# A change to a kernel

A Trainium2 kernel in raw Bass. Each change is traced through the code before it is run; then its result is given, and at the end why.

## The inputs

From the reference program:

~~~python
D_MODEL = 1024
BATCH = 1
SEQ = 1024
DEPTH = 1
D_MIX = D_MODEL
D_ATTN = D_MIX // 2
D_POOL = D_MIX - D_ATTN
HEAD_DIM = 64
N_Q_HEADS = D_ATTN // HEAD_DIM
N_KV_HEADS = 2
Q_PER_KV = N_Q_HEADS // N_KV_HEADS
D_KV = N_KV_HEADS * HEAD_DIM
WINDOW = 128
BLOCK = 128
N_BUCKETS = 32
MAX_DISTANCE = 128
POOL_WINDOWS = (2, 4, 8, 16)
N_POOL_GROUPS = len(POOL_WINDOWS)
POOL_GROUP = D_POOL // N_POOL_GROUPS
D_IN = 2 * D_ATTN + 2 * D_KV + 2 * D_POOL
EPS = 1e-6
NEG = -1e30
CHUNK = 64
N_PREV_CHUNKS = 8
BAND_CHUNKS = N_PREV_CHUNKS + 1
N_HEADS = 16
D_ATTN_2 = N_HEADS * HEAD_DIM
D_CONV = D_MODEL
CONV_WIDTH = 3
MAX_REL = 256
D_FF = 4 * D_MODEL
N_BRANCHES = 2
NEG_INF = -1e30
_drawn_inputs = setup_inputs
def setup_inputs(seed=0):
    out = dict(first_inputs(seed))
    for name, value in second_inputs(seed + 1).items():
        if name != "x":
            out[name + "_2"] = value
    return out
def setup_inputs(seed=0):
    import zlib
    import numpy as np
    out = dict(_drawn_inputs(seed))
    spreads = {}
    factors = {'attn_sink': 8.0,
     'q_norm_g_2': 8.0,
     'k_norm_g_2': 8.0,
     'rel_bias_2': 3.345,
     'conv_b_2': 7.381,
     'b_gate_2': 8.0}
    for name, (base, spread) in spreads.items():
        noise = np.random.default_rng([zlib.crc32(name.encode()), seed]).standard_normal(out[name].shape)
        drawn = base * np.exp(spread * noise) if base else spread * noise
        out[name] = __import__('jax').numpy.asarray(drawn.astype(out[name].dtype))
    for name, factor in factors.items():
        out[name] = (out[name] * factor).astype(out[name].dtype)
    return out
~~~

## The kernel

This version passes the check below. Parts that the changes do not touch are left out, as marked.

~~~python
import concourse.bass as bass
from concourse import mybir
from contextlib import ExitStack
import numpy as np
P = 128
T = 1024
NT = T // P
D = 1024
KB = D // P
CW = 256
HD = 64
EPS = 1e-6
# ... lines 13 to 18 left out
class Chain:
    def __init__(self, eng, sem, base=0):
        self.eng, self.sem, self.base, self.n = eng, sem, base, 0
    def __call__(self, ins):
        self.n += 1
        ins.then_inc(self.sem, 1)
        self.eng.wait_ge(self.sem, self.base + self.n)
    def close(self, count):
        assert self.n == count, (self.n, count)
# ... lines 28 to 32 left out
def program(nc, io, out):
    ctx = ExitStack()
    with ctx:
# ... lines 36 to 39 left out
        def dram(name, shape):
            return nc.dram_tensor(name, shape, F32, kind="Internal").ap()
# ... lines 42 to 44 left out
        qkv2 = dram("qkv2_tm", (T, 3072))
        feat2 = dram("feat2_fm", (5120, T))
        bcx2, gate2 = feat2[0:3072, :], feat2[3072:5120, :]
        ext1 = dram("ext1", (8, P, 512))
        ext2 = dram("ext2", (16, P, 768))
# ... lines 50 to 66 left out
            return start
        seg(io["w_in"], 0, 0, 7)
# ... lines 69 to 75 stand in the diff
        seg(io["w_conv_proj_2"], 0, 0, 4)
        W_OUT2 = seg(io["w_out_2"], 0, 0, 4, wide=2)
        W_MLP = []
        for g in range(8):
            W_MLP.append((seg(io["w_up_2"], 0, 512 * g, 2), seg(io["w_down_2"], 512 * g, 0, 2, wide=1)))
# ... lines 81 to 92 left out
        def load_weights(sp, first, last):
            for s0, s1, w, row0, col0, wide in segs:
# ... lines 95 to 98 left out
                def one(n, c):
                    if not (isinstance(n, int) and n == 0):
# ... lines 101 to 104 left out
                    else:
                        sp.dma_start(w_raw[:, :, :], wv[0][:, :, bass.ds(c * CW + col0, CW)]).then_inc(raw_in, 16)
                if hi - lo > 2 and lo > 0 and not wide:
                    with sp.Fori(0, hi - lo) as i:
# ... lines 109 to 122 left out
        def split_weights(pool, first, last, start, used, rolled=True):
            def one(n, slot):
                pool.wait_ge(raw_in, (n + 1) * 16)
                if not (isinstance(n, int) and n - 2 < start):
# ... lines 127 to 131 left out
            pairs = (last - first) // 2
            if pairs > 1 and rolled:
                with pool.Fori(0, pairs) as i:
                    one(i * 2 + first, slot_of(first))
                    one(i * 2 + (first + 1), slot_of(first + 1))
                first += 2 * pairs
            for n in range(first, last):
                one(n, slot_of(n))
        def feed(block, start, count, used):
            @block.sync
            def _(sp):
                load_weights(sp, start + 2, min(start + count + 2, N_CHUNKS))
            @block.gpsimd
            def _(pool):
                split_weights(pool, start + 1, min(start + count + 1, N_CHUNKS), start, used)
# ... lines 147 to 205 left out
        def phase_merge(start, feat_stored, banks_read):
# ... lines 207 to 211 left out
            opened = 6
            with ExitStack() as mem:
                phase_turn()
                yconv = sb(mem, "yconv", [P, KB, T])
                stage = sb(mem, "stage_g", [P, 2, T])
# ... lines 217 to 234 left out
                def row(source, k):
# ... lines 236 to 281 left out
                def _(act):
                    for ready in feat_stored:
                        act.wait_ge(*ready)
                    act.dma_start(cw[:, :, :], io["conv_w_2"]).then_inc(c_par, 16)
                    act.dma_start(cb[:, :], io["conv_b_2"]).then_inc(c_par, 16)
                    act.dma_start(gb[:, :], io["b_gate_2"]).then_inc(b_in, 16)
# ... lines 288 to 299 left out
                    def gate_out(w):
# ... lines 301 to 303 left out
                        nc.scalar.activation(stage[:, w % 2, :], both_banks((w + 2) % 4), ACT.Copy).then_inc(ev_gate, 1)
                        act.wait_ge(ev_gate, w + 1)
                        act.dma_start(gate2[(16 - GATES + w) * P:(17 - GATES + w) * P, :], stage[:, w % 2, :]).then_inc(st_gate[w % 2], 16)
                    def high(source, k):
# ... lines 308 to 317 left out
                        nc.scalar.activation(a_hi[:, k, :], row(source, k), ACT.Copy).then_inc(n_hi.sem, 1)
# ... lines 319 to 402 left out
        def phase_first():
# ... lines 404 to 437 left out
            with ExitStack() as mem:
# ... lines 439 to 473 left out
                def x_ready(eng, t):
                    eng.wait_ge(*row_in[t % 4].at(16 * (t // 4 + 1)))
# ... lines 476 to 480 left out
                def _(sp):
                    def load_x(t):
                        sp.dma_start(res[:, t, :], x_in[t * P:(t + 1) * P, :]).then_inc(row_in[t % 4].sem, 16)
                    def spread(ext, row, h0, h1, width, done):
                        sp.dma_start(ext[h0:h1].rearrange("h p n -> p h n"),
                                     row[h0:h1, :].unsqueeze(0).to_broadcast([P, h1 - h0, width])).then_inc(done, 16)
# ... lines 487 to 494 left out
                    sp.dma_start(g_pre[:, :], io["pre_norm_g"].partition_broadcast(P)).then_inc(gain_in, 16)
                    def load_part(part):
                        sp.dma_start(w_raw[:, 2 * part:2 * part + 2, :],
                                     io["w_in"][part * 2 * P:(part + 1) * 2 * P, 0:CW].rearrange("(k p) n -> p k n", p=P)
                                     ).then_inc(raw_part[part], 16)
# ... lines 500 to 508 left out
                    sp.dma_start(sink_t[:, :], io["attn_sink"].partition_broadcast(P)).then_inc(sink_in, 16)
# ... lines 510 to 528 left out
                def _(pool):
# ... lines 530 to 537 left out
                    for part in range(3):
                        pool.wait_ge(hi_part, part + 1)
                        ks = slice(2 * part, 2 * part + 2)
# ... lines 541 to 544 left out
                def _(pe):
# ... lines 546 to 560 left out
                    def project_kv(t, parts=(0, 1, 2, 3)):
# ... lines 562 to 567 left out
                        for part in parts:
                            if t == 0 and part < 3:
                                pe.wait_ge(lo_part, part + 1)
# ... lines 571 to 679 left out
                def _(act):
                    act.dma_start(tab2[:, :], io["rel_rev_2"]).then_inc(tab_in, 16)
                    act.dma_start(tab1[:, :], io["rel_bias"]).then_inc(tab_in, 16)
                    act.dma_start(onehot[:, :], io["onehot"]).then_inc(tab_in, 16)
# ... lines 684 to 723 left out
                    def fill_out(x):
# ... lines 725 to 734 left out
                        else:
                            row = index + (0 if kind == "a" else 4)
                            nc.scalar.activation(res[:, row, toks], ps[:, bank, :], ACT.Copy).then_inc(g_out, 1)
# ... lines 738 to 757 left out
                    def w_high(part):
                        act.wait_ge(raw_part[part], 16)
                        ks = slice(2 * part, 2 * part + 2)
                        nc.scalar.activation(w_hi[0][:, ks, :], w_raw[:, ks, :], ACT.Copy
                                             ).then_inc(hi_part if part < 3 else hi_done, 1)
# ... lines 763 to 958 left out
        def phase_mix():
            windows = (2, 4, 8, 16)
            order = (3, 2, 1, 0)
            opened = 6
            P_BANK = 6
            with ExitStack() as mem:
# ... lines 965 to 1091 left out
                def _(dve):
                    link = Chain(dve, self_)
                    def product(j):
                        dve.wait_ge(silued, j + 1)
                        nc.vector.tensor_tensor(res[:, j, :], res[:, j, :], o_all[:, j, :], ALU.mult).then_inc(prod_a, 1)
# ... lines 1097 to 1100 left out
                    def window_mean(i):
# ... lines 1102 to 1115 left out
                        def ends(row):
# ... lines 1117 to 1169 left out
        def phase_norm(name, out_start, opened, x_src, gain, post_gain, x_dst, next_dst, next_col, last_high, last_low, last_row, banks_read):
            O = out_start
            post = post_gain is not None
            ends = O + 7 if post else O + 6
# ... lines 1174 to 1177 left out
            with ExitStack() as mem:
# ... lines 1179 to 1186 left out
                stage = sb(mem, f"stage_{name}", [P, NT, 512]) if post else None
# ... lines 1188 to 1236 left out
                def _(pe):
# ... lines 1238 to 1270 left out
                    pe.wait_ge(*banks_read)
# ... lines 1272 to 1306 left out
                def _(act):
                    passed = [0]
                    def square(src, total):
                        if passed[0]:
                            act.wait_ge(squared, passed[0])
                        nc.scalar.activation(junk[:, 0:src.shape[-1]], src, ACT.Square, accum_out=total).then_inc(squared, 1)
# ... lines 1313 to 1369 left out
                    if post:
                        for t in range(NT):
                            act.wait_ge(next_b, t + 1)
                            nc.scalar.activation(stage[:, t, :], ps[:, t, :], ACT.Copy).then_inc(ev_tm, 2)
                            act.wait_ge(ev_tm, 8 + 2 * (t + 1))
                            act.dma_start(next_dst[t * P:(t + 1) * P, next_col:next_col + 512],
                                          stage[:, t, :]).then_inc(n_stored.sem, 16)
# ... lines 1377 to 1448 left out
        def phase_qkv(stored, spare_stored):
# ... lines 1450 to 1461 left out
            G_LAST = NS + 7 * (NG - 1)
            with ExitStack() as mem:
# ... lines 1464 to 1488 left out
                def operand(p):
# ... lines 1490 to 1492 left out
                    ks = slice(0, 4) if p in ("m1", "m6") else slice(4, 8)
# ... lines 1494 to 1531 left out
                def acc_free(eng, g, r):
                    eng.wait_ge(*(store_q[home(g, r)].at(16 * UNITS) if g < 2 else b_store[r].at(16 * (g - 1))))
# ... lines 1534 to 1554 left out
                def _(sp):
# ... lines 1556 to 1566 left out
                    def load_first():
                        c0 = 3072 + 512 * NG
                        sp.dma_start(first_raw, io["w_in_2"][:, c0:c0 + CW].rearrange("(k p) n -> p k n", p=P)).then_inc(raw_in, 16)
# ... lines 1570 to 1621 left out
                def _(pool):
                    pool.wait_ge(raw_in, (V + 2) * 16)
                    pieces(slot_of(V + 1), lambda: pool.wait_ge(hi_done, V + 2))
                    for s in range(NP):
# ... lines 1626 to 1632 left out
                        if s >= G_LAST + 3:
                            k = 2 * (s - G_LAST - 3)
                            if k == 0:
                                pool.wait_ge(hi_done, W_BCX2 + 1)
# ... lines 1637 to 1689 left out
                def _(act):
# ... lines 1691 to 1720 left out
                    def first_high():
                        act.wait_ge(*mm_b.at(G_LAST - NS + 2))
                        act.wait_ge(raw_in, (W_BCX2 + 1) * 16)
# ... lines 1724 to 1742 left out
                    for t in range(NT):
# ... lines 1744 to 1748 left out
                        act.dma_start(qkv2[t * P:(t + 1) * P, 2560:3072], spare[:, t % 4, :]).then_inc(v_store[t % 4].sem, 16)
# ... lines 1750 to 1770 left out
                    for s in range(NS, NP):
                        i, ends = s % 7, s >= G_LAST
# ... lines 1773 to 1794 left out
                def _(dve):
# ... lines 1796 to 1824 left out
                    def add_group(s):
# ... lines 1826 to 1832 left out
                        elif i in (3, 5):
# ... lines 1834 to 1838 left out
                        dst, src, op = {2: (c21, c11, ALU.add), 3: (c11, c11, ALU.add), 4: (c12, c12, ALU.add),
                                        5: (c21, c21, ALU.add), 6: (c21, c21, ALU.subtract)}[i]
                        nc.vector.tensor_tensor(dst, src, made, op).then_inc(b_added.sem, 1)
# ... lines 1842 to 1847 left out
                    def add_tile(s, t):
# ... lines 1849 to 1853 left out
                        elif i in (3, 5):
# ... lines 1855 to 1859 left out
                        dst, src, op = {2: (c21, c11, ALU.add), 3: (c11, c11, ALU.add), 4: (c12, c12, ALU.add),
                                        5: (c21, c21, ALU.add), 6: (c21, c21, ALU.subtract)}[i]
                        nc.vector.tensor_tensor(dst, src, ps[:, 4 * (s % 2) + t, :], op).then_inc(added.sem, 1)
# ... lines 1863 to 1898 left out
                    for s in range(NS):
# ... lines 1900 to 1902 left out
                        elif i == 6:
# ... lines 1904 to 1913 left out
                    for s in range(NS, NP):
                        i, ends = s % 7, s >= G_LAST
# ... lines 1916 to 1922 left out
                        elif i == 3:
                            weight_sum(position(s, "m4"))
                        elif i == 6 and not ends:
# ... lines 1926 to 1928 left out
                        if ends and i == 5:
                            dve.wait_ge(*plain_hi.at(1))
                            dve.wait_ge(*low_w.at(NP))
                            nc.vector.tensor_tensor(operand("m6")[1], spare[:, :, :], operand("m6")[0].bitcast(F32),
                                                    ALU.subtract).then_inc(plain_lo.sem, 1)
# ... lines 1934 to 1947 stand in the diff
                qk_raw = sb(mem, "qk_raw_2", [P, NT, 2, HD])
                v_raw = sb(mem, "v_raw_2", [P, NT, HD])
# ... lines 1950 to 1958 left out
                stage = sb(mem, "stage_2", [P, 2, 512])
# ... lines 1960 to 1972 left out
                mm_h, ev_h = S("mm_h"), S("ev_h")
                st_h = [S("st_h0"), S("st_h1")]
                src_v = src.rearrange("(t p) n -> p t n", p=P)
                @block.sync
                def _(sp):
# ... lines 1978 to 1992 stand in the diff
                    return ps[:, S_BANK:S_BANK + 2, 0:320] if nk == 5 else ps[:, S_BANK, 0:nk * P]
                def tile_view(tile, slot, c0, nk):
                    v = tile[:, slot, c0:c0 + nk * P]
                    return v.rearrange("p (a n) -> p a n", a=2) if nk == 5 else v
                def pt_groups(m):
                    k0, k1 = window(m % 8)
                    sl = k0 - (2 * ((m % 8) // 2) - back)
# ... lines 2000 to 2005 left out
                def _(pe):
# ... lines 2007 to 2025 left out
                    def values(i, m):
# ... lines 2027 to 2030 left out
                        for kb in range(first, last_kb + 1):
                            sl = kb - (2 * g - back)
# ... lines 2033 to 2045 left out
                    def product(chunk, x, ks, out_index):
                        fb, half = (x // 2) % 2, x % 2
                        slot = slot_of(w_start + (x + EARLY) // 4)
# ... lines 2049 to 2055 stand in the diff
                        for k in ks:
                            cols = slice(fb * P, (fb + 1) * P)
                            last = three_passes(lambda _: ps[:, G_BANK + x % 2, :], w_hi[slot][:, k, cols],
                                                w_lo[slot][:, k, cols],
                                                lambda _: a_hi[:, k, half * 512:(half + 1) * 512],
                                                lambda _: a_lo[:, k, half * 512:(half + 1) * 512],
# ... lines 2062 to 2073 stand in the diff
                            round_(0, x - 1)
                    pe.wait_ge(lo_r, 3)
# ... lines 2076 to 2096 stand in the diff
                        for raw, col in ((qk_raw[:, :, 0, :], head * HD + q_col), (qk_raw[:, :, 1, :], head * HD + k_col),
                                         (v_raw[:, :, :], head * HD + v_col))[:parts]:
                            act.dma_start(raw, src_v[:, :, bass.ds(col, HD)]).then_inc(head_in, 16)
                    def load_bias(head, slot):
                        for p0, p1, c0, c1 in bias_parts:
                            act.dma_start(bias[p0:p1, slot, c0:c1],
                                          bass.AP(ext.tensor, head * (P * 768) + (p0 * 767 + 127 + c0),
# ... lines 2104 to 2111 left out
                                                        ps[HD:P, T_BANK, :], ACT.Copy, scale=gains[HD:P, 0:1])
                        last.then_inc(hi_r, 1)
# ... lines 2114 to 2127 stand in the diff
                    for j in range(2):
                        act.dma_start(gains[j * HD:(j + 1) * HD, :], norm_gains[j].rearrange("(d o) -> d o", o=1)).then_inc(const_in, 16)
                    act.wait_ge(ext2_st, 64)
# ... lines 2131 to 2144 stand in the diff
                        act.wait_ge(*ready)
                    def exps(i, n):
# ... lines 2147 to 2153 left out
                    def body(i, first, last):
                        for n in range(STEPS + 2 if last else STEPS):
                            hh, nn = n // 8, n % 8
                            prepare = n < STEPS and not (last and n >= 8)
                            def high():
                                if n <= STEPS and not (first and n < 1):
                                    m = n - 1
                                    act.wait_ge(turned, i * STEPS + (m + 1))
                                    act.wait_ge(valued, i * 8 + (m // 2 + 1))
                                    for sl, cnt, bank, cols in pt_groups(m):
                                        ins = nc.scalar.activation(pt_hi[:, sl:sl + cnt, cols],
                                                                   ps[:, bank, 0:cnt * P].rearrange("p (j n) -> p j n", n=P),
                                                                   ACT.Copy)
# ... lines 2167 to 2182 stand in the diff
                                act.wait_ge(valued, i * 8 + (m // 2 + 2))
                                act.wait_ge(o_done, i * 8 + (m // 2 + 1))
                                nc.scalar.activation(o_tmp[:, :], ps[HD:P, O_BANK, 0:256], ACT.Copy).then_inc(o_half, 1)
                            if prepare:
                                head, slot = i * 2 + (hh + 1), (hh + 1) % 2
                                if nn == 0:
                                    act.wait_ge(shifted, i * STEPS + (8 * hh + 1))
                                    load_bias(head, slot)
                                if nn in (2, 5):
                                    round_hi(head, slot, nn // 4)
                                if nn == 3:
                                    v_high(head, slot)
# ... lines 2195 to 2206 stand in the diff
                                   (st_h[0], 16), (st_h[1], 16)):
                        dve.sem_inc(s_, n_)
# ... lines 2209 to 2235 left out
                    def largest(i, n, fresh):
# ... lines 2237 to 2240 left out
                        off = (k0 - (nn - back)) * P
# ... lines 2242 to 2252 left out
                    def body(i, first, last):
                        link = Chain(dve, dve_self, i * PER)
                        for n in range(STEPS + 2 if last else STEPS):
                            hh, nn = n // 8, n % 8
                            if n + 1 < STEPS or not last:
                                largest(i, n + 1, first and n < 3)
                            def low():
                                if n <= STEPS and not (first and n < 1):
                                    m = n - 1
                                    dve.wait_ge(hi_p, i * STEPS + (m + 1))
                                    for sl, cnt, bank, cols in pt_groups(m):
                                        ins = nc.vector.tensor_tensor(pt_lo[:, sl:sl + cnt, cols],
                                                                      ps[:, bank, 0:cnt * P].rearrange("p (j n) -> p j n", n=P),
                                                                      pt_hi[:, sl:sl + cnt, cols].bitcast(F32), ALU.subtract)
                                    ins.then_inc(lo_p, 1)
                            if n < STEPS:
                                s, w = n % 4, (window(nn)[1] - window(nn)[0]) * P
                                dve.wait_ge(exped, i * STEPS + (n + 1))
                                link(nc.vector.reciprocal(st[:, s, 3:4], st[:, s, 2:3]))
                                nc.vector.tensor_scalar(prob[:, s, 0:w], prob[:, s, 0:w], st[:, s, 3:4], None,
                                                        ALU.mult).then_inc(scaled, 1)
                            low()
                            if n % 2 and not (first and n < 2):
                                m = n - 2
                                h, g = m % STEPS // 8, (m % 8) // 2
                                dve.wait_ge(o_half, i * 8 + (m // 2 + 1))
                                pair = i + (m // STEPS)
                                out_rows = res[h * HD:(h + 1) * HD, bass.ds(pair, 1), g * 256:(g + 1) * 256]
                                nc.vector.tensor_tensor(out_rows.rearrange("p a n -> p (a n)"), ps[0:HD, O_BANK, 0:256],
                                                        o_tmp[:, :], ALU.add).then_inc(o_done, 1)
                            if n < STEPS and not (last and n >= 8):
                                head, slot = i * 2 + (hh + 1), (hh + 1) % 2
                                if nn == 5:
                                    v_low(head, slot)
                                if nn in (3, 6):
# ... lines 2288 to 2296 stand in the diff
        UP_SUMS = ("m2", "m5", "m1", "m6", "m7")
        UP_PLACE = {"m2": 0, "m4": 1, "m5": 2, "m3": 3, "m1": 0, "m6": 1, "m7": 2}
# ... lines 2299 to 2304 left out
        def up_quarter(side, p, last=False):
# ... lines 2306 to 2309 left out
        def up_sum(eng, p):
            a, b, op = {"m5": ("m5", "m3", ALU.add), "m2": ("m2", "m4", ALU.add), "m1": ("m1", "m3", ALU.add),
                        "m6": ("m6", "m1", ALU.subtract), "m7": ("m7", "m1", ALU.subtract)}[p]
            for k in range(0, 4, 2):
                last = eng.tensor_tensor(up_raw(p)[:, k:k + 2, :], up_raw(a)[:, k:k + 2, :], up_raw(b)[:, k:k + 2, :], op)
            last.then_inc(combined, 1)
        def up_operand(p):
# ... lines 2317 to 2319 left out
            ks = slice(0, 4) if p in ("m2", "m3") else slice(4, 8)
            toks = slice(0, 512) if p in ("m2", "m4") else slice(512, T)
            return a_hi[:, ks, toks], a_lo[:, ks, toks]
        def up_tile(p, fb, last=False):
# ... lines 2324 to 2339 left out
        def load_up(sp, i, c):
            cols = io["w_up_2"][:, i * 512 + c * CW:i * 512 + (c + 1) * CW].rearrange("(k p) n -> p k n", p=P)
            dst = raw_b[:, :, :].rearrange("p k (a n) -> p (k a) n", a=2) if c else w_raw[:, :, :]
            sp.dma_start(dst, cols).then_inc(b_in if c else a_in, 16)
        def phase_norm_last(opened, banks_read):
            O = W_OUT2
            RING, T_BANK = 4, 4
            with ExitStack() as mem:
# ... lines 2348 to 2356 left out
                def x_ready(eng, t):
                    eng.wait_ge(*row_in[t % 4].at(16 * (t // 4 + 1)))
                def x2_stored(eng, t):
                    eng.wait_ge(*row_in[t % 4].at(16 * (t // 4 + 3)))
# ... lines 2361 to 2368 left out
                def _(sp):
                    for t in range(NT):
                        if t == 4:
                            sp.dma_start(g_pre[:, :], io["norm2_g_2"].partition_broadcast(P)).then_inc(n_gain_in.sem, 16)
# ... lines 2373 to 2424 left out
                def _(pe):
# ... lines 2426 to 2445 left out
                    pe.wait_ge(*banks_read)
# ... lines 2447 to 2474 left out
                def _(act):
                    passed = [0]
                    def square(src, total):
                        if passed[0]:
                            act.wait_ge(*n_squared.at(passed[0]))
                        nc.scalar.activation(junk[:, 0:src.shape[-1]], src, ACT.Square, accum_out=total).then_inc(n_squared.sem, 1)
# ... lines 2481 to 2566 left out
        def phase_mlp():
# ... lines 2568 to 2574 left out
            PARTS = ("m4", "m3", "m5", "m2", "m1", "m6", "m7")
            PART_OF = {"m4": C22, "m3": C11, "m5": C21, "m2": C12, "m1": C22, "m6": C12, "m7": C21}
# ... lines 2577 to 2586 left out
            with ExitStack() as mem:
# ... lines 2588 to 2597 left out
                def quadrant(s):
                    ks, toks = ((0, 0), (4, 0), (4, 512), (0, 512))[s % 4]
                    return (slice(ks, ks + 4), slice(toks, toks + 512))
                def down_operand(side, s):
                    ks, toks = quadrant(s)
# ... lines 2603 to 2626 left out
                def _(sp):
                    down_rows = io["w_down_2"].rearrange("(g b i k p) n -> g b i p k n", g=4, b=2, i=2, p=P)
                    def load_down(g, h, i, j):
                        dst, done = {(0, 0): (r2, a_in), (0, 1): (r0, b_in), (1, 0): (r0, b_in), (1, 1): (r1, c_in)}[i, j]
                        for b in range(2):
                            rows = down_rows[2 * g + h, b, i][:, :, j * 512:(j + 1) * 512]
                            sp.dma_start(dst[h][:, 2 * b:2 * b + 2, :], rows).then_inc(done, 16)
# ... lines 2634 to 2636 left out
                    def store_part(i, p):
# ... lines 2638 to 2643 left out
                        else:
                            sp.wait_ge(u_sum, NT + 5 * i + PARTS.index(p) - 1)
                        row = UP.index(p) * 2048 + 256 * i
                        src = quarters(i)[:, PART_OF[p], :].rearrange("p (b n) -> p b n", b=2)
                        sp.dma_start(u_parts[row:row + 256, :].rearrange("(b p) n -> p b n", p=P), src).then_inc(u_st, 16)
                    def load_part(s, done):
                        p, g, h = of(s)
                        row = UP.index(p) * 2048 + 1024 * g + 512 * h
# ... lines 2652 to 2733 left out
                    for r, c, p in ((0, 1, "m3"), (1, 1, "m6"), (1, 0, "m4"), (0, 0, "m7")):
                        for t in range(4):
                            sp.wait_ge(ev_p, 8 * GROUPS + 4 * (NP - 7 + DOWN.index(p)) + t + 1)
                            cols, row = slice(c * 512, (c + 1) * 512), r * 4 + t
                            if p == "m7" and t == 3:
                                cols = slice(0, 256)
                            sp.dma_start(out[0, row * P:(row + 1) * P, cols], res[:, row, cols]).then_inc(n_stored.sem, 16)
# ... lines 2741 to 2744 left out
                def _(pool):
# ... lines 2746 to 2754 left out
                    def body(i):
                        for p in UP[4 if i == 0 else 0:]:
                            up_low(i, p, i == GROUPS - 1)
                            if i == 0 and p != "m7":
                                for q, t in TURNED_SUMS[8:10] if p == "m1" else TURNED_SUMS[10:12]:
                                    turned_add(q, t)
# ... lines 2761 to 2770 left out
                def _(pe):
# ... lines 2772 to 2776 left out
                    def body(i):
                        first, last = i == 0, i == GROUPS - 1
                        if not first:
                            pe.wait_ge(ev_p, i * 8 - 2)
                            up(i, "m2", last)
                            pe.wait_ge(ev_p, i * 8 - 1)
                            up(i, "m4", last)
                            pe.wait_ge(ev_p, i * 8)
                        else:
                            pe.wait_ge(*n_lo.at(0))
                        up(i, "m5", last)
                        if first:
                            pe.wait_ge(u_lo, 8)
                        up(i, "m3", last)
                        pe.wait_ge(copied, i * 4 + 2)
                        if first:
                            pe.wait_ge(u_lo, 12)
                        up(i, "m1", last)
                        pe.wait_ge(copied, i * 4 + 3)
                        pe.wait_ge(ev_p, i * 8 + 1)
                        if first:
                            pe.wait_ge(u_lo, 16)
                        up(i, "m6", last)
                        pe.wait_ge(copied, i * 4 + 4)
                        pe.wait_ge(ev_p, i * 8 + 2)
                        if first:
                            pe.wait_ge(u_lo, SPLIT_UP)
                        up(i, "m7", last)
                    for i in range(GROUPS):
                        body(i)
                    for s in range(ND):
                        product, h = s // 2, s % 2
# ... lines 2809 to 2812 left out
                        for t in range(4):
                            if h == 0:
                                if product < 2:
                                    pe.wait_ge(ev_p, 8 * GROUPS - 1 + product)
                                else:
                                    pe.wait_ge(ev_p, 8 * GROUPS + 4 * (product - 2) + t + 1)
# ... lines 2819 to 2826 left out
                def _(act):
# ... lines 2828 to 2862 left out
                    def body(i):
# ... lines 2864 to 2935 left out
                    for i in range(GROUPS):
                        body(i)
# ... lines 2938 to 2944 left out
                def _(dve):
# ... lines 2946 to 2960 left out
                    def part_sums(i, parts, tile):
# ... lines 2962 to 2964 left out
                        elif parts[0] == "m6":
# ... lines 2966 to 2970 left out
                    def staged_low(s, ks):
                        for k in ks:
# ... lines 2973 to 2975 left out
                    def body(i):
                        first, last, tile = i == 0, i == GROUPS - 1, quarters(i)
                        if first:
                            operand_low(0, "m1")
                        else:
                            add(i, 0, tile)
                        dve.wait_ge(w_ready, i * 7 + 3)
                        dve.wait_ge(combined, i * 5 + 4)
                        up_sum(nc.vector, "m7")
                        if first:
                            operand_low(1, "m6")
                            add(0, 0, tile)
                            operand_low(2, "m7")
                        add(i, 1, tile)
                        if first:
                            dve.wait_ge(b_in, 32)
                            up_sum(nc.vector, "m2")
                        else:
                            part_sums(i - 1, ("m6", "m7"), quarters(i - 1))
                        add(i, 2, tile)
                        add(i, 3, tile)
                        if not first and not last:
                            dve.wait_ge(b_in, i * 16 + 32)
                            up_sum(nc.vector, "m2")
                        elif last:
                            staged_low(0, range(4))
                        add(i, 4, tile)
                        add(i, 5, tile)
                        if not last:
                            dve.wait_ge(a_in, i * 16 + 32)
                            up_sum(nc.vector, "m5")
                        else:
                            staged_low(1, range(4))
                        add(i, 6, tile)
                        add(i, 7, tile)
                        if not last:
                            dve.wait_ge(w_ready, i * 7 + 9)
                            up_sum(nc.vector, "m1")
                            dve.wait_ge(combined, i * 5 + 8)
                            up_sum(nc.vector, "m6")
                            part_sums(i, ("m5", "m2", "m1"), tile)
                    for i in range(GROUPS):
                        body(i)
# ... lines 3019 to 3071 left out
        with nc.Block() as block:
            phase_first()
            opened, last_of_mix = phase_mix()
# ... lines 3075 to 3083 stand in the diff
            phase_norm_last(opened, banks_read)
            with ExitStack() as op_mem:
                op_hi = sb(op_mem, "mlp_op_hi", [P, 3, 4, 512], F32R)
                op_lo = sb(op_mem, "mlp_op_lo", [P, 3, 4, 512], F32R)
            part = sb(u_mem, "mlp_part", [P, 3, 4, 512])
# ... lines 3089 to 3114 left out
def kernel(**inputs):
# ... lines 3116 to 3120 left out
    arrays, io = {}, {}
    def give(name, a):
        a = _np.ascontiguousarray(a)
        arrays[f"in_{name}_dram"] = a
        io[name] = nc.dram_tensor(f"in_{name}_dram", a.shape, _mybir.dt.from_np(a.dtype), kind="ExternalInput").ap()
    for name in ("pre_norm_g", "attn_sink", "pool_w", "w_out", "post_norm_g"):
        give(name, _np.asarray(inputs[name])[0])
    for name in ("x", "rel_bias", "norm1_g_2", "w_in_2", "q_norm_g_2", "k_norm_g_2",
# ... lines 3129 to 3139 left out
    program(nc, io, out)
    r = _run(nc, [arrays], core_ids=[0])
    return r.results[0]["out_0_dram"]
~~~

## The check

Each version is built for the chip and then run in the instruction-level simulator with its race detector on. The run must end, and the outputs must be finite and agree with the reference within bounds. A version can fail by a data race, a semaphore race, a deadlock, NaN or inf, wrong values, a read of memory that it has not written, or a refusal by the build. The simulator fills memory that was never written with NaN and refuses most reads of bytes that still belong to an earlier tile.

## Change 1, to the kernel above

~~~diff
--- before.py
+++ after.py
@@ -69,7 +69,8 @@
         W_U1 = seg(io["w_in"], 0, 1792, 2)
         W_OUT1 = seg(io["w_out"], 0, 0, 4, wide=2)
         W_V2 = seg(io["w_in_2"], 0, 2048, 4, wide=2)
-        BCX_GROUPS = 1
+        BCX_GROUPS = 3
+        FILL_CHUNKS = 13
         W_BCX2 = seg(io["w_in_2"], 0, 3072 + 512 * BCX_GROUPS, 12 - 2 * BCX_GROUPS)
         W_GATE = seg(io["w_gate_2"], 0, 0, 8)
         W_AP = seg(io["w_attn_proj_2"], 0, 0, 4)
@@ -1934,14 +1935,20 @@
             return ([b_added.at(b_added_to(NP - 5)), b_added.at(b_added_to(NP - 4))],
                     [*((v.at(32)) for v in v_store), store_q[0, 0].at(32), store_q[1, 0].at(32)],
                     [store_q[0, 1].at(32), store_q[1, 1].at(32), b_store[0].at(16 * NG), b_store[1].at(16 * NG)])
-        def phase_attention(pairs, src, q_col, k_col, v_col, back, ext, norm_gains, w_start, dst, banks_read, ready_first, ready_rest):
+        def phase_attention(pairs, src, q_col, k_col, v_col, back, ext, norm_gains, w_start, fill_chunks, dst, banks_read, ready_first, ready_rest):
             nslot = back + 2
             wmax = (back + 1) * P
             STEPS = 16
             EARLY = 4
-            TAIL = 2 * (STEPS + 2)
-            def tail_step(x):
-                return next(n for n in range(STEPS + 2) if 8 * KB * (2 * n + 2) // TAIL >= KB * (x + 1))
+            FILLED = 4 * (fill_chunks - 1)
+            PARTS = 2 * (STEPS * pairs + 2)
+            def filled_to(part):
+                return FILLED * KB * part // PARTS
+            def last_step(x):
+                return next(n for n in range(PARTS // 2) if filled_to(2 * n + 2) >= KB * (x + 1))
+            OUT_AT = {last_step(x) + 1: x for x in range(FILLED)}
+            STORE_AT = {n + 1: x for n, x in OUT_AT.items()}
+            assert len(OUT_AT) == FILLED
             S_BANK, PT_BANK, O_BANK, G_BANK, T_BANK = 0, 2, 4, 5, 7
             with ExitStack() as mem:
                 phase_turn()
@@ -1978,15 +1985,13 @@
                     for ready in ready_first:
                         sp.wait_ge(*ready)
                     sp.dma_start(v_raw[:, :, :], src_v[:, :, v_col:v_col + HD]).then_inc(head_in, 16)
-                feed(block, w_start, 2 * pairs + 1, lambda j: (mm_h, j * 4 + 4))
+                feed(block, w_start, fill_chunks, lambda j: (mm_h, j * 4 + 4))
                 bias_parts = [(0, HD, 0, wmax - HD), (HD, P, HD, wmax)]
                 def window(b):
                     return max(0, b - back), b + 1
-                def pair_loop(eng, body):
-                    body(0, True, False)
-                    with eng.Fori(0, pairs - 2) as j:
-                        body(j + 1, False, False)
-                    body(pairs - 1, False, True)
+                def pair_loop(body):
+                    for i in range(pairs):
+                        body(i, i == 0, i == pairs - 1)
                 def pieces(nk):
                     return [(0, 0, nk * P)] if nk < 5 else [(0, 0, 320), (1, 320, 640)]
                 def score_view(nk):
@@ -2049,7 +2054,7 @@
                         if 0 in ks:
                             if x % 4 == 0:
                                 pe.wait_ge(split_done, chunk + 1)
-                            if isinstance(out_index, int) and out_index < 2:
+                            if out_index < 2:
                                 pe.wait_ge(*banks_read[out_index])
                             else:
                                 pe.wait_ge(ev_h, out_index - 1)
@@ -2062,12 +2067,12 @@
                                                 (0,), k == 0, k == KB - 1)
                         if KB - 1 in ks:
                             last.then_inc(mm_h, 1)
-                    def product_part(i, n, h, last):
-                        part = 2 * n + h
-                        ends = (8 * KB * part // TAIL, 8 * KB * (part + 1) // TAIL) if last else (2 * part, 2 * part + 2)
-                        for x in range(ends[0] // KB, (ends[1] - 1) // KB + 1):
-                            ks = range(max(ends[0] - x * KB, 0), min(ends[1] - x * KB, KB))
-                            product(i * 2 + (w_start + 1 + x // 4), x, ks, i * 8 + (EARLY + x))
+                    def product_part(i, n, h):
+                        part = 2 * (STEPS * i + n) + h
+                        begin, end = filled_to(part), filled_to(part + 1)
+                        for x in range(begin // KB, (end + KB - 1) // KB):
+                            ks = range(max(begin - x * KB, 0), min(end - x * KB, KB))
+                            product(w_start + 1 + x // 4, x, ks, EARLY + x)
                     for x in range(EARLY):
                         product(w_start, x - EARLY, range(KB), x)
                         if x in (1, 2):
@@ -2076,21 +2081,21 @@
                     scores(0, 0, 0)
                     def body(i, first, last):
                         for n in range(STEPS + 2 if last else STEPS):
-                            product_part(i, n, 0, last)
+                            product_part(i, n, 0)
                             if first and n == 0:
                                 scores(0, 1, 0)
                             if n % 2 and not (first and n < 2):
                                 values(i, n - 2)
                             if n <= STEPS and not (first and n < 1):
                                 turn(i, n - 1)
-                            product_part(i, n, 1, last)
+                            product_part(i, n, 1)
                             if n + 2 < STEPS or not last:
                                 if (n + 2) % 8 in (0, 4):
                                     pe.wait_ge(lo_r, i * 4 + (2 * ((n + 2) // 8) + (n + 2) % 8 // 4 + 2))
                                 scores(i, n + 2, (n + 2) // 8 % 2)
                             if n % 8 in (1, 4) and not (last and n >= 8):
                                 round_(i * 2 + (n // 8 + 1), n % 8 // 4)
-                    pair_loop(pe, body)
+                    pair_loop(body)
                 @block.scalar
                 def _(act):
                     def load_head(head, parts=3):
@@ -2114,14 +2119,14 @@
                     def v_high(head, slot):
                         act.wait_ge(head_in, (head + 1) * 48)
                         nc.scalar.activation(v_st[:, slot, :, 0:HD], v_raw[:, :, :], ACT.Copy).then_inc(hi_v, 1)
-                    def product_out(i, x):
-                        act.wait_ge(mm_h, i * 8 + (EARLY + x + 1))
-                        act.wait_ge(st_h[x % 2], (i * 4 + (EARLY + x) // 2 + 1) * 16)
+                    def product_out(x):
+                        act.wait_ge(mm_h, EARLY + x + 1)
+                        act.wait_ge(st_h[x % 2], ((EARLY + x) // 2 + 1) * 16)
                         nc.scalar.activation(stage[:, x % 2, :], ps[:, G_BANK + x % 2, :], ACT.Copy).then_inc(ev_h, 1)
-                    def product_store(i, x):
-                        act.wait_ge(ev_h, i * 8 + (EARLY + x + 1))
-                        act.dma_start(dst[bass.ds(i * (4 * P) + (EARLY + x) // 2 * P, P), (x % 2) * 512:(x % 2 + 1) * 512],
-                                      stage[:, x % 2, :]).then_inc(st_h[x % 2], 16)
+                    def product_store(x):
+                        act.wait_ge(ev_h, EARLY + x + 1)
+                        row = (EARLY + x) // 2 * P
+                        act.dma_start(dst[row:row + P, (x % 2) * 512:(x % 2 + 1) * 512], stage[:, x % 2, :]).then_inc(st_h[x % 2], 16)
                     for ready in ready_first:
                         act.wait_ge(*ready)
                     load_head(0, 2)
@@ -2131,14 +2136,14 @@
                     load_bias(0, 0)
                     v_high(0, 0)
                     for r in range(2):
-                        product_out(0, r - EARLY)
-                        product_store(0, r - EARLY)
+                        product_out(r - EARLY)
+                        product_store(r - EARLY)
                         if r == 0:
                             act.wait_ge(const_ok, 1)
                         round_hi(0, 0, r)
                     nc.scalar.activation(st[:, 3, 3:4], zero[:, 0:1], ACT.Exp)
-                    product_out(0, 2 - EARLY)
-                    product_store(0, 2 - EARLY)
+                    product_out(2 - EARLY)
+                    product_store(2 - EARLY)
                     act.wait_ge(lo_r, 3)
                     load_head(1)
                     for ready in ready_rest:
@@ -2167,16 +2172,11 @@
                                     ins.then_inc(hi_p, 1)
                             if n + 1 < STEPS or not last:
                                 exps(i, n + 1)
-                            if last and n >= 2:
-                                for x in range(8):
-                                    if n == tail_step(x) + 2:
-                                        product_store(i, x)
-                                    if n == tail_step(x) + 1:
-                                        product_out(i, x)
-                            elif n % 2 == 0:
-                                product_out(i, n // 2 - 1)
-                            else:
-                                product_store(i, n // 2 - 1)
+                            step = STEPS * i + n
+                            if step in STORE_AT:
+                                product_store(STORE_AT[step])
+                            if step in OUT_AT:
+                                product_out(OUT_AT[step])
                             high()
                             if n % 2 and not (first and n < 2):
                                 m = n - 2
@@ -2195,12 +2195,12 @@
                                 if nn == 7 and not last:
                                     act.wait_ge(lo_r, i * 4 + (2 * hh + 5))
                                     load_head(i * 2 + (hh + 2))
-                    pair_loop(act, body)
-                    for x in range(8):
-                        if tail_step(x) + 1 >= STEPS + 2:
-                            product_out(pairs - 1, x)
-                        if tail_step(x) + 2 >= STEPS + 2:
-                            product_store(pairs - 1, x)
+                    pair_loop(body)
+                    for x in range(FILLED):
+                        if last_step(x) + 1 >= PARTS // 2:
+                            product_out(x)
+                        if last_step(x) + 2 >= PARTS // 2:
+                            product_store(x)
                 @block.vector
                 def _(dve):
                     for s_, n_ in ((shifted, 1), (lo_p, 1), (o_done, 1), (valued, 1), (lo_r, 1),
@@ -2288,9 +2288,9 @@
                                     round_lo(head, slot, nn // 4)
                         if not last:
                             link.close(PER)
-                    pair_loop(dve, body)
-            products = 8 * pairs + EARLY
-            return ([(st_h[s], 16 * (4 * pairs + EARLY // 2 + 1)) for s in range(2)],
+                    pair_loop(body)
+            products = FILLED + EARLY
+            return ([(st_h[s], 16 * (products // 2 + 1)) for s in range(2)],
                     [[(o_done, 8 * pairs + 1), (ev_h, products - 1)], [(ev_h, products), (lo_r, 4 * pairs + 1)],
                      [(shifted, STEPS * pairs + 1)], [(lo_p, STEPS * pairs + 1)]])
         UP = ("m2", "m4", "m5", "m3", "m1", "m6", "m7")
@@ -3075,9 +3075,9 @@
             o_mem.close()
             stored2, spare_stored = phase_norm("n2", W_OUT1, opened, x_in, io["norm1_g_2"], io["post_norm_g"], x1, qkv2, 2048, *last_of_mix)
             banks_read, ready_first, ready_rest = phase_qkv(stored2, spare_stored)
-            feat_stored, banks_read = phase_attention(8, qkv2, 0, 1024, 2048, 4, ext2, (io["q_norm_g_2"], io["k_norm_g_2"]), W_BCX2, feat2[512 * BCX_GROUPS:, :],
+            feat_stored, banks_read = phase_attention(8, qkv2, 0, 1024, 2048, 4, ext2, (io["q_norm_g_2"], io["k_norm_g_2"]), W_BCX2, FILL_CHUNKS, feat2[512 * BCX_GROUPS:, :],
                             banks_read, ready_first, ready_rest)
-            opened, banks_read = phase_merge(W_GATE + 5 + 2 * BCX_GROUPS, feat_stored, banks_read)
+            opened, banks_read = phase_merge(W_BCX2 + FILL_CHUNKS, feat_stored, banks_read)
             u_mem = ctx.enter_context(ExitStack())
             raw_b = sb(u_mem, "mlp_raw_b", [P, KB // 2, 512])
             raw_c = sb(u_mem, "mlp_raw_c", [P, KB // 2, 512])
~~~

### Trace

1. The hunks, in order.
   - Hunk 1: `BCX_GROUPS` goes from 1 to 3 and `FILL_CHUNKS = 13` is new. The `W_BCX2` segment goes from 10 chunks to 6, and every later chunk index drops by 4.
   - Hunk 2: `phase_attention` takes `fill_chunks`. New names are `FILLED`, `PARTS`, `filled_to`, `last_step`, `OUT_AT` and `STORE_AT`.
   - Hunk 3: `feed` gets `fill_chunks` in place of 17, and `pair_loop` becomes an unrolled Python loop.
   - Hunks 4 and 5 (tensor engine): the `out_index` test, `product_part` with a global `x`, banks 5 and 6, semaphores `mm_h`, `ev_h`, `split_done`.
   - Hunk 6: `pair_loop` calls.
   - Hunks 7 and 8 (scalar engine): `product_out` and `product_store` lose `i`, and the prelude calls are rewritten. They touch `stage`, `st_h`, `ev_h`, `dst`.
   - Hunk 9: the body's out and store schedule comes from the two dictionaries.
   - Hunk 10: the trailing loop.
   - Hunk 11: the returned thresholds.
   - Hunk 12: call sites, with the merge starting at `W_BCX2 + FILL_CHUNKS`.

2. Chunk accounting. Before, attention took 17 chunks from `W_BCX2`: 10 bcx plus 7 gate. Now it takes 13: 6 plus 7. The merge therefore starts at `W_GATE + 7` in both versions. Rows are 13*256 = 3328 from feat2 row 1536, ending at 4864. Before, they were 17*256 = 4352 from row 512, also ending at 4864. The remaining gate rows begin at gate2 row 1792, as before. The shift of 4 keeps chunk parity, so a two-slot `slot_of` keeps its slots. The index arithmetic closes.

3. The feed. The gpsimd split covers chunks start+1 to start+13, six rolled pairs and one left over. `used(j)` is `(mm_h, j * 4 + 4)`. The last chunk has j = 11 and needs 48, of 52 products intended. If the products all run, this wait is met. The loader reaches start+14 = `W_GATE + 8`, the first chunk of `W_AP`, which exists.

4. `phase_qkv` with more groups. `acc_free` waits on `b_store[r].at(16 * (g - 1))` for g at least 2, so group 2 waits for one store on that semaphore. The return asks `16 * NG`. Those agree with one store of 16 per group and r. The definition of `NG`, the group bodies and `b_added_to` are left out, so nothing more can be decided there.

5. The new schedule in numbers. `FILLED` = 4*12 = 48. `PARTS` = 2*(128 + 2) = 260. `filled_to(part)` = 384*part//260.
   - x = 0 needs 8. Part 4 gives 5 and part 6 gives 8, so `last_step(0)` = 2.
   - x = 1 needs 16. Part 10 gives 14 and part 12 gives 17, so `last_step(1)` = 5.
   - x = 47 needs 384, reached at part 260, so its step is 129.

   A step adds about 2.95 units against 8 per product, so no two products share a step. `assert len(OUT_AT) == FILLED` holds. `OUT_AT` begins {3: 0, 6: 1, ...} and `STORE_AT` begins {4: 0, 7: 1, ...}.

6. Tensor engine. The early loop `for x in range(EARLY)` runs four products, x - EARLY = -4, -3, -2, -1, in banks 5, 6, 5, 6, so `mm_h` reaches 4. For index 3 (x = -1) the wait is `ev_h` at least 2. In the body x = 0 has out_index 4 and waits for `ev_h` at least 3. x = 1 waits for 4, and x = 2 waits for 5. In `product_part`, part 0 covers 0 to 1 and gives x range 0 to 1, and an empty part would give an empty `ks` at most. `ks` is never misaligned with x.

7. Who evacuates each early product? The prelude prints `product_out(r - EARLY)` for r = 0, 1, which is x = -4 and -3, then `product_out(2 - EARLY)`, x = -2. That makes three copies, so `ev_h` = 3. The removed body did the fourth: at n = 0, `product_out(i, n // 2 - 1)` is x = -1, and at n = 1 `product_store` is x = -1 as well. The removed lines served x = -1 at i = 0 and, at later i, the previous pair's x = 7.

8. Does the replacement cover x = -1? `OUT_AT = {last_step(x) + 1: x for x in range(FILLED)}` starts at x = 0. `STORE_AT` is built from it. The trailing loop is also `range(FILLED)`. The prelude hunk runs on without a gap to `act.wait_ge(*ready)` and `def exps`, leaving no place for another call. The elided interior of `exps` stood in the passing version, where n = 0 already did this copy, so an extra one there would have broken that count. Product -1 is never copied out and never stored.

9. Is `ev_h` raised anywhere else? The vector engine's initial `sem_inc` list names `shifted`, `lo_p`, `o_done`, `valued`, `lo_r` and the two `st_h`, not `ev_h`. The store of x = -4 waits for `ev_h` at least 1 after one copy, which is consistent with a start at zero.

10. Run the scalar engine forward with step = n for i = 0.
    - Steps 0, 1, 2: no key in either dictionary.
    - Step 3: `product_out(0)` waits for `mm_h` at least 5. The tensor engine's x = 0 passed `ev_h` at least 3 and finishes in its step 2, so `mm_h` is 5. The `st_h[0]` wait is (4//2 + 1)*16 = 48: the initial 16 plus the stores of -4 and -2, met. The copy raises `ev_h` to 4.
    - Step 4: `product_store(0)` executes `act.wait_ge(ev_h, EARLY + x + 1)`, which is 5. Only the scalar engine's own `product_out` raises `ev_h`, the next such call is at step 6, and the count stands at 4. The engine's instruction stream stops here for ever.

11. Effects around it. The tensor engine's x = 1 waits for `ev_h` at least 4, so it passes and overwrites bank 6 with product -1 unread. Both writes are on the tensor engine, which completes matmuls in order, and nothing reads in between, so no race arises from it. x = 2 would ask for 5. The `low` steps need the scalar engine's `hi_p`, so the vector engine stops, and the feed stops at `used`. Even without the stall at step 4, the returned `(ev_h, products)` asks for 52 where only 51 increments exist.

12. Other places. `product_out` for x = 1 would need `st_h[1]` at 48, but only 16 plus the store of -3 gives 32, so that is a second starved wait from the same omission. Unrolling `pair_loop` makes `i` an integer. `bass.ds(pair, 1)` and similar uses take integers in the old first and last calls already. Instruction count grows without a stated limit here.

13. Weighing. The lost x = -1 copy leaves `ev_h` one short, and the stall at scalar step 4 occurs on every schedule. Wrong or missing feature rows would follow only if the run went on. A fault in the left-out group code of `phase_qkv` at three groups is possible but has no support in the printed lines. The forecast is a hang in attention, with the scalar engine waiting for `ev_h` to reach 5.

Verdict before the run: it deadlocks (chance of passing: 3 in 100).

### Result

The version deadlocked.

~~~text
DeadlockException: Deadlock detected!
simulate(): machine quiescent with 14 timeline(s) still parked — deadlock:
  Core 0: ACT waits for an instruction of its own.
  The program has branches, so an instruction said to be still to come may never run.
  Core 0: ACT is stuck at I-11451 (DMACopy, kernel.py:2129): ev_h_2 (Sem233) is 4 and must be >= 5. ACT I-11472 (Activation, kernel.py:2125) would add 1, but comes 14 instructions after this wait, on the same engine; 46 more instructions would add to it.
  Core 0: PL is stuck at I-7878 (TensorTensor, k
~~~

## Trying a fix

Steps 7, 8 and 10 of the trace already found this fault. ACT I-11451 at kernel.py:2129 is `product_store(0)`: its `ev_h` is 4 and must be 5, because the copy of product -1 is absent. I-11472, 14 instructions later, is the copy of product 1.

~~~diff
--- before.py
+++ after.py
@@ -1947,7 +1947,7 @@
             def last_step(x):
                 return next(n for n in range(PARTS // 2) if filled_to(2 * n + 2) >= KB * (x + 1))
-            OUT_AT = {last_step(x) + 1: x for x in range(FILLED)}
+            OUT_AT = {0: -1, **{last_step(x) + 1: x for x in range(FILLED)}}
             STORE_AT = {n + 1: x for n, x in OUT_AT.items()}
-            assert len(OUT_AT) == FILLED
+            assert len(OUT_AT) == FILLED + 1
             S_BANK, PT_BANK, O_BANK, G_BANK, T_BANK = 0, 2, 4, 5, 7
             with ExitStack() as mem:
~~~

Product -1 is copied at step 0 and, through `STORE_AT`, stored at step 1, as in the passing version. Keys 0 and 1 are free, since product 0 uses 3 and 4. `ev_h` then ends at 52, and each `st_h` gets 26 stores and its initial 16, the 432 that is returned. The assertion still forbids collisions. What remains is a fault in the merge or in left-out group code that the stall hid; the printed counts show none. Chance of passing: 88 in 100.

The patched version passed the check.

The pass confirms that the patch cures the fault: the missing copy and store now run, and `ev_h` can reach the returned 52. It gives up no part of the change. The assertion's new count follows from the added entry. The trailing loop needs no mending, since -1 falls inside the body. No race or wrong value appeared in the simulator; the patched version was not run on a chip.

## Why change 1 failed

The deciding rule is in the code: a wait on `ev_h` counts copies on one in-order stream, so one omitted copy leaves every later store one short, and the copy that could make up the count stands behind the blocked store. Before the change, the index `n // 2 - 1` protected these lines: it is -1 at the first pair's n = 0, which made the copy, and at n = 1, which made the store. A chip would hang too, since nothing else printed raises `ev_h`; not run.

The trace in hindsight. The forecast of a hang was right, and steps 7, 8 and 10 decided it. Step 8 argued about the left-out interior of `exps`; the count in the message confirms that no copy hides there. Step 4's doubt about three groups in `phase_qkv` rested on left-out lines; the patched version keeps three groups and passes, which settles it for the simulator check. The second starved wait of step 12, `st_h[1]` at 48 against 32, is absent from the patched version, where the store of -1 supplies the missing 16. Step 11's account of the feed stays only likely.

To carry over. When a software-pipelined loop's drain schedule is rebuilt as a table, list every product issued before the loop and check that each has a copy and a store in the prelude, table or tail, because the old loop's first trip may have drained the last early one through an index of -1.
